# A change to a kernel

A Trainium2 kernel in raw Bass. Each change is traced through the code before it is run; then its result is given, and at the end why.

## The inputs

From the reference program:

~~~python
D_MODEL = 1024
BATCH = 1
SEQ = 1024
DEPTH = 1
CHUNK = 64
Q_BLOCK = 128
EPS = 1e-6
A_HEADS = 8
A_HEAD_DIM = 64
A_Q_LORA = 256
A_KV_LORA = 256
IDX_HEADS = 8
IDX_DIM = 64
IDX_TOPK_MAX = 256
ATTN_SCALE = A_HEAD_DIM ** -0.5
IDX_SCALE = (IDX_HEADS * IDX_DIM) ** -0.5
B_HEADS = 4
B_HEAD_DIM = 128
B_QK = B_HEADS * B_HEAD_DIM
CONV_WIDTH = 4
REL_BUCKETS = 32
REL_MAX_DIST = 128
MEM_LEN = 256
X_HEADS = 4
X_HEAD_DIM = 128
P_HEADS = 8
N_KEYS = 128
N_EXPERTS = N_KEYS * N_KEYS
P_TOPK = 16
P_QDIM = 256
P_TOKEN_BLOCK = 128
COL_WIDTHS = (A_Q_LORA, A_KV_LORA, IDX_DIM, IDX_HEADS, B_QK, B_QK, B_QK, B_QK, B_HEADS, B_HEADS)
IN_COLS = sum(COL_WIDTHS)
MIX_WIDTH = A_HEADS * A_HEAD_DIM + B_HEADS * B_HEAD_DIM
kernel_name = 'hybrid_dsa_gdn_peer_block'
~~~

The reference program's inputs, by name, type and shape:

~~~text
x: float32 [1, 1024, 1024]
mem: float32 [1, 256, 1024]
g_mix: float32 [1, 1024]
w_in: float32 [1, 1024, 2640]
g_cq: float32 [1, 256]
g_ckv: float32 [1, 256]
g_kidx: float32 [1, 64]
w_uq: float32 [1, 256, 8, 64]
w_iq: float32 [1, 256, 8, 64]
w_uk: float32 [1, 256, 8, 64]
w_uv: float32 [1, 256, 8, 64]
rel_bias: float32 [32, 8]
conv_w: float32 [1, 4, 1536]
A_log: float32 [1, 4]
dt_bias: float32 [1, 4]
g_onorm: float32 [1, 128]
w_out: float32 [1, 1024, 1024]
g_cross: float32 [1, 1024]
g_mem: float32 [1, 1024]
wq_x: float32 [1, 1024, 4, 128]
wk_x: float32 [1, 1024, 4, 128]
wv_x: float32 [1, 1024, 4, 128]
wo_x: float32 [1, 4, 128, 1024]
g_ffn: float32 [1, 1024]
w_pq: float32 [1, 1024, 8, 256]
sub_keys: float32 [1, 8, 2, 128, 128]
u_emb: float32 [1, 16384, 1024]
v_emb: float32 [1, 16384, 1024]
g_final: float32 [1024]
~~~

## The kernel

This version passes the check below. Parts that the changes do not touch are left out, as marked.

~~~python
from contextlib import ExitStack, contextmanager
import math
import numpy as np
import concourse.bass as bass
from concourse import mybir
P = 128
D_MODEL, SEQ = 1024, 1024
NT = SEQ // P
DK = D_MODEL // P
CHUNK = 64
EPS = 1e-6
A_HEADS, A_DIM, A_LORA = 8, 64, 256
# ... lines 13 to 17 left out
P_HEADS, N_KEYS, P_TOPK = 8, 128, 16
REL_BUCKETS, REL_MAX_DIST = 32, 128
NEAR = 2 * P
# ... lines 21 to 41 left out
def phase(nc, name, signals):
    sems = {n: nc.alloc_semaphore(f"{name}_{n}") for n in signals.split()}
    yield sems
    nc.clear_and_free_semaphores(list(sems.values()))
    nc.all_engine_barrier()
class Order:
    def __init__(self, eng, sem, base=0):
        self.eng, self.sem, self.base, self.n = eng, sem, base, 0
    def then(self, ins):
        self.n += 1
        ins.then_inc(self.sem, 1)
        self.eng.wait_ge(self.sem, self.base + self.n)
def bcast(ap, axis, n):
    shape = list(ap.shape)
    shape.insert(axis, n)
    return ap.unsqueeze(axis).to_broadcast(shape)
def wait(eng, sem, value):
    if not isinstance(value, int) or value > 0:
        eng.wait_ge(sem, value)
# ... lines 61 to 65 left out
        last = pe.matmul(out, lhsT=ll, rhs=rh, start=False, stop=(k == chunks - 1))
    return last
def load_all(nc, name, pairs):
    with phase(nc, name, "loaded") as s, nc.Block() as block:
# ... lines 70 to 74 left out
def norm_transposed(nc, name, src, dram, gain, ident, outT, tiles, outL=None):
    with ExitStack() as ctx:
        sb = lambda n, sh: ctx.enter_context(nc.sbuf_tensor(f"{name}_{n}", sh, F32))
        ps = ctx.enter_context(nc.psum_tensor(f"{name}_ps", [P, 4, 512], F32))
# ... lines 79 to 86 left out
        s = ctx.enter_context(phase(nc, name, "eps_ready squared rooted inverted scaled transposed evac_v evac_s " + " ".join(f"src{t}" for t in range(tiles))))
# ... lines 88 to 94 left out
        def _(act):
# ... lines 96 to 103 left out
            act.activation(root[:, :], ssq[:, :], ACT.Sqrt, bias=epst[:, :], scale=1.0 / D_MODEL).then_inc(s["rooted"], 1)
            for b in range(0 if outL else 1, groups * DK, 1 if outL else 2):
                k, g = b // groups, b % groups
                act.wait_ge(s["transposed"], b + 1)
                act.activation(outT[:, k, g * per * P:(g + 1) * per * P], ps[:, b % 4, 0:per * P], ACT.Copy, scale=gain[:, k:k + 1]).then_inc(s["evac_s"], 1)
        @block.vector
        def _(dve):
# ... lines 111 to 116 left out
            if outL:
                for b in range(groups * DK):
# ... lines 119 to 121 left out
                    dve.scalar_tensor_tensor(outL[:, k, cols], ps[:, b % 4, 0:per * P], gain[:, k:k + 1], outT[:, k, cols].bitcast(F32), ALU.mult, ALU.subtract).then_inc(s["evac_v"], 1)
                return
            for b in range(0, groups * DK, 2):
                k, g = b // groups, b % groups
                dve.wait_ge(s["transposed"], b + 1)
                dve.tensor_scalar(outT[:, k, g * per * P:(g + 1) * per * P], ps[:, b % 4, 0:per * P], gain[:, k:k + 1], None, ALU.mult).then_inc(s["evac_v"], 1)
        @block.tensor
        def _(pe):
            for b in range(groups * DK):
# ... lines 131 to 137 left out
                for j in range(per):
                    last = pe.transpose(ps[:, b % 4, j * P:(j + 1) * P], normed[:, g * per + j, k * P:(k + 1) * P], ident)
                last.then_inc(s["transposed"], 1)
def project(nc, a, hT, nat, proj, ident):
    w_in = a["w_in"].rearrange("(k p) c -> p k c", p=P)
    chunks = 3 * B_QK // P
    with ExitStack() as ctx:
# ... lines 145 to 151 left out
        psn = ctx.enter_context(nc.psum_tensor("psn", [P, 4, 512], F32))
        pst = ctx.enter_context(nc.psum_tensor("pst", [P, 2, 1024], F32))
        s = ctx.enter_context(phase(nc, "project", "cw_loaded wc0 wc1 w1_loaded w2_loaded w3_loaded padded chunk_done raw_ready conv_step conv_done silu_done nat_done nat_evac tok_done tok_evac"))
# ... lines 155 to 201 left out
        def _(act):
            for c in range(chunks):
# ... lines 204 to 208 left out
                act.activation(raw[:, c % 2, CONV - 1:], psn[:, 2 * (c % 2):2 * (c % 2) + 2, :].rearrange("p a n -> p (a n)"), ACT.Copy).then_inc(s["raw_ready"], 1)
# ... lines 210 to 212 left out
            for w, loaded, count, col, width in groups:
                for t in range(NT):
                    act.wait_ge(s["tok_done"], n + 1)
                    act.activation(proj[:, t, col:col + width], psn[:, n % 4, 0:width], ACT.Copy).then_inc(s["tok_evac"], 1)
# ... lines 217 to 239 left out
def delta_net(nc, a, proj, nat, mix, scratch, consts):
    H, W = B_HEADS, B_HEADS * P
    ident, tri, dmask, strict, lev, levT = (consts[n] for n in ("ident", "tri", "dmask", "strict", "lev", "levT"))
    with ExitStack() as ctx:
        sb = lambda n, sh: ctx.enter_context(nc.sbuf_tensor(n, sh, F32))
        pt = [ctx.enter_context(nc.psum_tensor(f"dn{i}", [P, 512], F32)) for i in range(8)]
# ... lines 246 to 267 left out
        s = ctx.enter_context(phase(nc, "delta",
            "rows_loaded dt_added abs_done negexp_done plus_one_done log_done alog_done gate_ready sums_mm sums_ready gate_exps beta_ready "
            "vorder aorder ssq_ready root_ready nat_ready diag_ready transposed qT_ready row_mm kk_mm dexp_ready "
# ... lines 271 to 280 left out
        def _(act):
# ... lines 282 to 287 left out
            act.activation(soft[:, :, :], abs_[:, :, :], ACT.Exp, scale=-1.0).then_inc(s["negexp_done"], 1)
# ... lines 289 to 294 left out
            with act.Fori(0, NT) as t:
# ... lines 296 to 298 left out
                act.activation(qT[:, :, :], h4(pq), ACT.Copy)
                act.activation(kT[:, :, :], h4(pk), ACT.Copy)
                act.activation(qdT[:, :, :], h4(pd), ACT.Copy).then_inc(s["qT_ready"], 1)
# ... lines 302 to 304 left out
                act.activation(intraT[:, :, :], h4(pk), ACT.Copy).then_inc(s["intraT_ready"], 1)
                for l in range(5):
                    act.wait_ge(s["y_mm"], t * 5 + l + 1)
                    act.activation(y[:, :, :], h4(pd), ACT.Copy).then_inc(s["y_ready"], 1)
                act.wait_ge(s["uw_mm"], t + 1)
                act.activation(wT[:, :, :], h4(px), ACT.Copy).then_inc(s["wT_ready"], 1)
                act.activation(zs[:, :, :], proj[:, bass.ds(t, 1), N_Z:].rearrange("p a (h n) -> p (a h) n", h=H), ACT.Silu).then_inc(s["z_ready"], 1)
                act.wait_ge(s["oss_ready"], t + 1)
                act.activation(oroot[:, :], oss[:, :], ACT.Sqrt, bias=epst[:, :], scale=1.0 / B_DIM).then_inc(s["oroot_ready"], 1)
        @block.tensor
        def _(pe):
# ... lines 316 to 319 left out
            with pe.Fori(0, NT) as t:
# ... lines 321 to 375 left out
        def _(dve):
            order = Order(dve, s["vorder"])
            ab = proj[:, :, N_A:N_A + H]
            row = lambda r: bcast(r[:, :], 1, NT)
# ... lines 380 to 397 left out
            dve.sem_inc(s["state_ready"], 1)
            with dve.Fori(0, NT) as t:
                order = Order(dve, s["vorder"], t * VSTEPS + base)
                one = lambda z: z[:, bass.ds(t, 1), :].rearrange("p a h -> p (a h)")
                wide = lambda z: bcast(one(z), 2, P)
                qkt = nat[:, bass.ds(t, 1), 0:2 * W].rearrange("p a (h n) -> p (a h) n", n=P)
                vt = nat[:, bass.ds(t, 1), 2 * W:3 * W].rearrange("p a (h n) -> p (a h) n", n=P)
                order.then(dve.tensor_tensor(sq[:, :, :], qkt, qkt, ALU.mult))
                dve.tensor_reduce(ssq[:, :], sq[:, :, :], AX.X, ALU.add).then_inc(s["ssq_ready"], 1)
                order.then(dve.tensor_tensor(diag[:, :, :], bcast(ident, 1, H), bcast(g4[:, 0, bass.ds(t, 1), :].rearrange("p a h -> p (a h)"), 2, P), ALU.mult))
                dve.sem_inc(s["diag_ready"], 1)
# ... lines 409 to 412 left out
                order.then(dve.tensor_tensor(qk[:, :, :], qkt, bcast(rinv[:, :], 2, P), ALU.mult))
# ... lines 414 to 417 left out
                order.then(dve.scalar_tensor_tensor(dexp[:, :, :], h4(pg), -1.0, bcast(dmask, 1, H), ALU.mult, ALU.add))
                dve.tensor_tensor(dexp[:, :, :], dexp[:, :, :], bcast(g4[:, 0, bass.ds(t, 1), :].rearrange("p a h -> p (a h)"), 2, P), ALU.add).then_inc(s["dexp_ready"], 1)
# ... lines 420 to 422 left out
                order.then(dve.tensor_tensor(dstr[:, :, :], decay[:, :, :], bcast(strict, 1, H), ALU.mult))
# ... lines 424 to 426 left out
                order.then(dve.tensor_tensor(x[:, :, :], m[:, :, :], bcast(lev, 1, H), ALU.mult))
                order.then(dve.scalar_tensor_tensor(x[:, :, :], x[:, :, :], -1.0, bcast(ident, 1, H), ALU.mult, ALU.add))
                dve.wait_ge(s["mT_mm"], t + 1)
                order.then(dve.tensor_copy(mT[:, :, :], h4(pq)))
                order.then(dve.tensor_tensor(xT[:, :, :], mT[:, :, :], bcast(levT[:, 0, :], 1, H), ALU.mult))
                order.then(dve.scalar_tensor_tensor(xT[:, :, :], xT[:, :, :], -1.0, bcast(ident, 1, H), ALU.mult, ALU.add))
                for l in range(5):
                    dve.tensor_tensor(cT[:, :, :], mT[:, :, :], bcast(levT[:, l + 1, :], 1, H), ALU.mult).then_inc(s["c_ready"], 1)
# ... lines 435 to 440 left out
                for c in range(2):
# ... lines 442 to 445 left out
                    order.then(dve.tensor_tensor(state[:, :, :], state[:, :, :], bcast(dch[:, c, bass.ds(t, 1), :].rearrange("p a h -> p (a h)"), 2, P), ALU.mult))
# ... lines 447 to 451 left out
                order.then(dve.tensor_tensor(o[:, :, :], o[:, :, :], bcast(gon[:, :], 1, H), ALU.mult))
# ... lines 453 to 456 left out
                dve.tensor_tensor(mix[:, bass.ds(t, 1), W:2 * W].rearrange("p a (h n) -> p (a h) n", n=P), o[:, :, :], bcast(orinv[:, :], 2, P), ALU.mult).then_inc(s["block_done"], 1)
                assert order.n == VSTEPS
def shape_constants():
# ... lines 460 to 474 left out
    return {
        "ident": f(np.eye(P)), "flip": f(np.eye(P)[::-1]), "ones": f(np.ones((P, P))), "tri": f(tri),
        "dmask": f(np.where(lower, 0, MASKED)), "strict": f(lower & (i[:, None] > i[None, :])),
        "lev": f(lev[0]), "levT": f(np.stack([z.T for z in lev], 1)),
        "row_starts": f(np.broadcast_to(np.concatenate([[0], np.arange(16, 72, 8), np.arange(72, 80)]), (P, P_TOPK))),
        "relhot": f(relhot), "iota": f(np.broadcast_to(i[None, :], (P, P))),
    }
def sparse_prepare(nc, a, proj, gains, consts, idxT, qiT, qT, kT, v, widx, near):
    with ExitStack() as ctx:
# ... lines 484 to 490 left out
        shifted = sb("sp_shifted", [P, A_HEADS, NEAR])
        pt = [ctx.enter_context(nc.psum_tensor(f"sp{i}", [P, 512], F32)) for i in range(8)]
        s = ctx.enter_context(phase(nc, "sparse_prep", "w_iq w_uq w_uk w_uv relb_loaded bias_mm bias_ready bias_stored near_loaded eps_ready squared rooted vorder normed transposed lat_ready proj_mm evac"))
# ... lines 494 to 499 left out
        def _(sp):
# ... lines 501 to 506 left out
            sp.dma_start(shifted[:, :, :], bass.AP(a["bias_rows"].tensor, 0, [[1, P], [NREL, A_HEADS], [1, NEAR]])).then_inc(s["near_loaded"], 16)
        @block.scalar
        def _(act):
# ... lines 510 to 518 left out
            act.activation(root[:, 0:2], ssq[:, 0:2], ACT.Sqrt, bias=epst[:, :], scale=1.0 / A_LORA).then_inc(s["rooted"], 1)
            act.activation(root[:, 2], ssq[:, 2], ACT.Sqrt, bias=epst[:, :], scale=1.0 / IDX_DIM).then_inc(s["rooted"], 1)
            for i, (j, half) in enumerate(banks):
                act.wait_ge(s["transposed"], i + 1)
                out = latT[:, j] if j < 4 else idxT
                act.activation(out[:, half * 512:(half + 1) * 512], pt[i % 8][:, :], ACT.Copy, scale=gains[:, j:j + 1]).then_inc(s["lat_ready"], 1)
        @block.tensor
        def _(pe):
# ... lines 527 to 539 left out
            for i, (name, src, dst, scale, m, half) in enumerate(heads):
                pe.wait_ge(s[name], 16)
                if i >= 8:
                    pe.wait_ge(s["evac"], i - 7)
# ... lines 544 to 547 left out
            for t in range(NT):
                i = len(heads) + t
                pe.wait_ge(s["evac"], i - 7)
# ... lines 551 to 554 left out
            for j in range(4):
                i = len(heads) + NT + j
                pe.wait_ge(s["evac"], i - 7)
                pe.matmul(pt[i % 8][:, :], lhsT=consts["flip"], rhs=shifted[:, 2 * j:2 * j + 2, :].rearrange("p h c -> p (h c)"), start=True, stop=True).then_inc(s["proj_mm"], 1)
        @block.vector
        def _(dve):
            order = Order(dve, s["vorder"])
# ... lines 562 to 567 left out
            for g in range(2):
                dve.tensor_tensor(proj[:, :, g * A_LORA:(g + 1) * A_LORA], proj[:, :, g * A_LORA:(g + 1) * A_LORA], bcast(rinv[:, g], 2, A_LORA), ALU.mult).then_inc(s["normed"], 1)
            for twice in range(2):
                last = dve.tensor_tensor(keys[:, :, twice, :], proj[:, :, N_IDX:N_IDX + IDX_DIM], bcast(rinv[:, 2], 2, IDX_DIM), ALU.mult)
            last.then_inc(s["normed"], 1)
            for i, (name, src, dst, scale, m, half) in enumerate(heads):
                dve.wait_ge(s["proj_mm"], i + 1)
                dve.tensor_scalar(dst[:, m, half * 512:(half + 1) * 512], pt[i % 8][:, :], scale, None, ALU.mult).then_inc(s["evac"], 1)
            for t in range(NT):
                i = len(heads) + t
                dve.wait_ge(s["proj_mm"], i + 1)
                dve.tensor_copy(v[:, t, :], pt[i % 8][:, :]).then_inc(s["evac"], 1)
            for j in range(4):
                i = len(heads) + NT + j
                dve.wait_ge(s["proj_mm"], i + 1)
                dve.tensor_copy(near[:, 2 * j:2 * j + 2, :].rearrange("p h c -> p (h c)"), pt[i % 8][:, :]).then_inc(s["evac"], 1)
def sparse_attention(nc, idxT, qiT, qT, kT, v, widx, near, mix, ident):
    H = A_HEADS
    with ExitStack() as ctx:
# ... lines 587 to 592 left out
        psS = ctx.enter_context(nc.psum_tensor("sa_ps", [P, 2, 1024], F32))
        psT = ctx.enter_context(nc.psum_tensor("sa_psT", [P, 1024], F32))
        psO = ctx.enter_context(nc.psum_tensor("sa_psO", [P, 2, 512], F32))
        s = ctx.enter_context(phase(nc, "sparse", "dots_mm relu_done relu_used vorder logit_done max_ready exp_done prob_mm prob_ready out_mm out_done"))
# ... lines 597 to 608 left out
        def _(pe):
            def transpose_probs(n):
                b, h = divmod(n, H)
                pe.wait_ge(s["exp_done"], n + 1)
# ... lines 613 to 625 left out
            for u, (b, kind, h, n) in enumerate(uses):
# ... lines 627 to 631 left out
                query, key = (qiT, idxT) if kind == "index" else (qT, kT[:, h // 2])
                for c in range(0, W, 512):
                    e = min(W, c + 512)
                    last = pe.matmul(psS[:, u % 2, c:e], lhsT=query[r, h // 2, b * P:(b + 1) * P], rhs=key[r, c:e], start=True, stop=True)
# ... lines 636 to 645 left out
        def _(act):
            def probs_out(n):
# ... lines 648 to 651 left out
                act.activation(probT[:, n % 2, 0:b + 1, :].rearrange("p j q -> p (j q)"), psT[:, 0:(b + 1) * P], ACT.Copy).then_inc(s["prob_ready"], 1)
            for u, (b, kind, h, n) in enumerate(uses):
# ... lines 654 to 659 left out
                else:
                    act.wait_ge(s["max_ready"], n + 1)
                    act.activation(logit[:, n % 2, 0:W], logit[:, n % 2, 0:W], ACT.Exp, bias=nmax[:, b % 2, h:h + 1], accum_out=rsum[:, b % 2, h:h + 1]).then_inc(s["exp_done"], 1)
# ... lines 663 to 666 left out
        def _(dve):
            order = Order(dve, s["vorder"])
            def outputs(b):
                dve.wait_ge(s["out_mm"], H * (b + 1))
                order.then(dve.reciprocal(rinv[:, :], rsum[:, b % 2, :]))
                dve.tensor_tensor(mix[:, b, 0:H * A_DIM].rearrange("p (h d) -> p h d", h=H), psO[:, b % 2, :].rearrange("p (h d) -> p h d", h=H), bcast(rinv[:, :], 2, A_DIM), ALU.mult).then_inc(s["out_done"], 1)
# ... lines 673 to 705 left out
def mix_out(nc, a, mix, x, ident):
    with ExitStack() as ctx:
# ... lines 708 to 710 left out
        pst = ctx.enter_context(nc.psum_tensor("mo_t", [P, 4, 512], F32))
        psy = ctx.enter_context(nc.psum_tensor("mo_y", [P, 4, 512], F32))
        s = ctx.enter_context(phase(nc, "mix_out", "w_loaded x_loaded transposed mixT_ready y_mm y_added"))
# ... lines 714 to 737 left out
        def _(act):
            for b in range(2 * DK):
                half, k = divmod(b, DK)
                act.wait_ge(s["transposed"], b + 1)
                act.activation(mixT[:, k, half * 512:(half + 1) * 512], pst[:, b % 4, :], ACT.Copy).then_inc(s["mixT_ready"], 1)
# ... lines 743 to 750 left out
def cross_project(nc, a, hT, memT, qT, kT, v):
    with ExitStack() as ctx:
        w = {n: ctx.enter_context(nc.sbuf_tensor(f"cp_{n}", [P, DK, 512], F32)) for n in ("wk_x", "wv_x", "wq_x")}
        ps = ctx.enter_context(nc.psum_tensor("cp_ps", [P, 4, 512], F32))
        s = ctx.enter_context(phase(nc, "cross_proj", "wk_x wv_x wq_x proj_mm evac"))
# ... lines 756 to 765 left out
        def _(pe):
            for i, (name, lhsT, rhs, out, width) in enumerate(jobs):
                pe.wait_ge(s[name], 16)
                if i >= 4:
                    pe.wait_ge(s["evac"], i - 3)
                for k in range(DK):
                    last = pe.matmul(ps[:, i % 4, 0:width], lhsT=lhsT(k), rhs=rhs(k), start=(k == 0), stop=(k == DK - 1))
                last.then_inc(s["proj_mm"], 1)
        @block.vector
        def _(dve):
            for i, (name, lhsT, rhs, out, width) in enumerate(jobs):
                dve.wait_ge(s["proj_mm"], i + 1)
                dve.tensor_copy(out, ps[:, i % 4, 0:width]).then_inc(s["evac"], 1)
def cross_attend(nc, a, qT, kT, v, x, ident):
    H, SCALE = X_HEADS, X_DIM ** -0.5
    with ExitStack() as ctx:
# ... lines 782 to 787 left out
        psL = ctx.enter_context(nc.psum_tensor("ca_l", [P, H, MEM], F32))
        psT = ctx.enter_context(nc.psum_tensor("ca_t", [P, H, 2, P], F32))
        psO = ctx.enter_context(nc.psum_tensor("ca_o", [P, H, P], F32))
        psY = ctx.enter_context(nc.psum_tensor("ca_y", [P, 2, 512], F32))
        s = ctx.enter_context(phase(nc, "cross", "wo_loaded logit_mm vorder max_ready exp_done prob_ready probT_mm probT_ready o_mm oT_ready y_mm y_added"))
# ... lines 793 to 797 left out
        def _(pe):
            def logits(t):
                if t >= 1:
                    pe.wait_ge(s["exp_done"], t)
# ... lines 802 to 827 left out
        def _(act):
            for t in range(NT):
# ... lines 830 to 832 left out
                for h in range(H):
                    last = act.activation(prob[:, t % 2, h, :], psL[:, h, :], ACT.Exp, bias=nmax[:, h:h + 1], scale=SCALE, accum_out=rsum[:, h:h + 1])
                last.then_inc(s["exp_done"], 1)
                act.wait_ge(s["probT_mm"], t + 1)
                act.activation(probT[:, :, :, :], psT[:, :, :, :], ACT.Copy).then_inc(s["probT_ready"], 1)
                act.wait_ge(s["o_mm"], t + 1)
                act.activation(oT[:, :, :], psO[:, :, :], ACT.Copy).then_inc(s["oT_ready"], 1)
        @block.vector
        def _(dve):
            order = Order(dve, s["vorder"])
            for t in range(NT):
# ... lines 844 to 846 left out
                dve.wait_ge(s["exp_done"], t + 1)
                order.then(dve.reciprocal(rinv[:, :], rsum[:, :]))
                dve.tensor_tensor(prob[:, t % 2], prob[:, t % 2], bcast(rinv[:, :], 2, MEM), ALU.mult).then_inc(s["prob_ready"], 1)
                dve.wait_ge(s["y_mm"], t + 1)
                dve.tensor_tensor(x[:, t, :], x[:, t, :], psY[:, :, :].rearrange("p a n -> p (a n)"), ALU.add).then_inc(s["y_added"], 1)
def route_scores(nc, a, hT, hL, top, topi):
    NS = 2 * P_HEADS
    with ExitStack() as ctx:
# ... lines 855 to 858 left out
        psq = ctx.enter_context(nc.psum_tensor("rs_q", [P, 2, 1024], F32))
        pss = ctx.enter_context(nc.psum_tensor("rs_s", [P, 2, 1024], F32))
        s = ctx.enter_context(phase(nc, "route", "keys_loaded w0 w1 w_high w_low kept q_mm q_ready s_mm s_ready vorder picked"))
# ... lines 862 to 864 left out
        def _(sp):
            for i in range(NS):
                if i >= 2:
                    sp.wait_ge(s["w_low"], i - 1)
                sp.dma_start(w[:, i % 2], w_pq[:, :, i * P:(i + 1) * P]).then_inc(s[f"w{i % 2}"], 16)
                if i == 1:
                    sp.dma_start(keys[:, :, :], a["sub_keys"]).then_inc(s["keys_loaded"], 16)
                    sp.dma_start(a["h_high"], hT[:, :, :].bitcast(F32)).then_inc(s["kept"], 16)
                    sp.dma_start(a["h_low"], hL[:, :, :].bitcast(F32)).then_inc(s["kept"], 16)
            sp.wait_ge(s["kept"], 32)
        @block.tensor
        def _(pe):
            def scores(i):
                pe.wait_ge(s["q_ready"], i + 1)
                if i >= 2:
                    pe.wait_ge(s["s_ready"], i - 1)
                for t in range(NT):
                    last = pe.matmul(pss[:, i % 2, t * P:(t + 1) * P], lhsT=qT[:, i % 2, t * P:(t + 1) * P], rhs=keys[:, i, :], start=True, stop=True)
                last.then_inc(s["s_mm"], 1)
            for i in range(NS):
                pe.wait_ge(s["w_low"], i + 1)
                if i >= 2:
                    pe.wait_ge(s["q_ready"], i - 1)
                for half in range(2):
                    cols = slice(half * 512, (half + 1) * 512)
                    last = product(pe, psq[:, i % 2, cols], lambda k: (wh[:, i % 2, k, :], wl[:, i % 2, k, :]), lambda k: (hT[:, k, cols], hL[:, k, cols]), DK)
                last.then_inc(s["q_mm"], 1)
                if i == 0:
                    pe.wait_ge(s["keys_loaded"], 16)
                else:
                    scores(i - 1)
            scores(NS - 1)
        @block.scalar
        def _(act):
            def scores_out(i):
                act.wait_ge(s["s_mm"], i + 1)
                if i >= 2:
                    act.wait_ge(s["picked"], i - 1)
                act.activation(sc[:, i % 2].rearrange("p t k -> p (t k)"), pss[:, i % 2, :], ACT.Copy).then_inc(s["s_ready"], 1)
            def weights_high(i):
                act.wait_ge(s[f"w{i % 2}"], 16 * (i // 2 + 1))
                if i >= 2:
                    act.wait_ge(s["q_mm"], i - 1)
                act.activation(wh[:, i % 2], w[:, i % 2], ACT.Copy).then_inc(s["w_high"], 1)
            weights_high(0)
            for i in range(NS):
                if i + 1 < NS:
                    weights_high(i + 1)
                act.wait_ge(s["q_mm"], i + 1)
                if i >= 2:
                    act.wait_ge(s["s_mm"], i - 1)
                act.activation(qT[:, i % 2, :], psq[:, i % 2, :], ACT.Copy).then_inc(s["q_ready"], 1)
                if i >= 1:
                    scores_out(i - 1)
            scores_out(NS - 1)
        @block.vector
        def _(dve):
            order = Order(dve, s["vorder"])
            def weights_low(i):
                dve.wait_ge(s["w_high"], i + 1)
                dve.tensor_tensor(wl[:, i % 2], w[:, i % 2], wh[:, i % 2].bitcast(F32), ALU.subtract).then_inc(s["w_low"], 1)
            weights_low(0)
            weights_low(1)
            for i in range(NS):
                if i + 2 < NS:
                    weights_low(i + 2)
                dve.wait_ge(s["s_ready"], i + 1)
                for r in range(2):
                    part = slice(8 * r, 8 * r + 8)
                    for t in range(NT):
                        last = dve.max(top[:, t, i, part], sc[:, i % 2, t, :])
                    order.then(last)
                    for t in range(NT):
                        last = dve.max_index(topi[:, t, i, part], top[:, t, i, part], sc[:, i % 2, t, :])
                    if r == 0:
                        for t in range(NT):
                            last = dve.match_replace(sc[:, i % 2, t, :], top[:, t, i, part], sc[:, i % 2, t, :], TAKEN)
                        order.then(last)
                last.then_inc(s["picked"], 1)
def route_gates(nc, a, top, topi, consts):
# ... lines 945 to 952 stand in the diff
        sb = lambda n, sh, dt=F32: ctx.enter_context(nc.sbuf_tensor(n, sh, dt))
        routeT = sb("rg_routeT", [P, 2, 3, P])
        keyf = sb("rg_keyf", [P, NT, 2 * H, K])
        cand, hot = sb("rg_cand", [P, H, NC]), sb("rg_hot", [P, 2, H * K, K])
        best, pos = sb("rg_best", [P, H, K]), sb("rg_pos", [P, H * K], U32)
        low3, posf, low3f, col = sb("rg_low3", [P, H * K], U32), sb("rg_posf", [P, H * K]), sb("rg_low3f", [P, H * K]), sb("rg_col", [P, H * K])
        colr = sb("rg_colr", [P, H * K])
        sel = sb("rg_sel", [P, 2, 3, H * K])
        gsum, ginv = sb("rg_gsum", [P, H]), sb("rg_ginv", [P, H])
# ... lines 962 to 979 stand in the diff
            order.then(dve.tensor_copy(keyf[:, :, :, :], topi))
            rows = keyf[:, :, 0::2, :].rearrange("p t h k -> p (t h) k")
            for i in range(K - 1, 0, -1):
                last = dve.tensor_tensor(rows[:, :, i], rows[:, :, i], rows[:, :, i - 1], ALU.subtract)
                order.then(last)
            dve.sem_inc(s["keyf_ready"], 1)
            dve.sem_inc(s["gate_mm"], SLOTS)
            def choose(t):
                s1, s2 = pair(top, t, 0), pair(top, t, 1)
                dve.tensor_tensor(cand[:, :, 0:K], bcast(s1[:, :, 0], 2, K), s2, ALU.add)
                dve.tensor_tensor(cand[:, :, K:LAST].rearrange("p h (i j) -> p h i j", j=W), bcast(s1[:, :, 1:W], 3, W), bcast(s2[:, :, 0:W], 2, W - 1), ALU.add)
                order.then(dve.tensor_tensor(cand[:, :, LAST:], s1[:, :, W:], bcast(s2[:, :, 0], 2, K - W), ALU.add))
                for r in range(2):
                    part = slice(8 * r, 8 * r + 8)
                    for h in range(H):
                        last = dve.max(best[:, h, part], cand[:, h, :])
                    order.then(last)
                    for h in range(H):
                        last = dve.max_index(pos[:, h * K + 8 * r:h * K + 8 * r + 8], best[:, h, part], cand[:, h, :])
                    if r == 0:
                        for h in range(H):
                            last = dve.match_replace(cand[:, h, :], best[:, h, part], cand[:, h, :], TAKEN)
                    order.then(last)
                if t >= 2:
                    dve.wait_ge(s["transposed"], t - 1)
                gate = sel[:, t % 2, 2, :].rearrange("p (h k) -> p h k", h=H)
                dve.tensor_tensor(gate, best[:, :, :], bcast(best[:, :, 0], 2, K), ALU.subtract).then_inc(s["shifted"], 1)
                dve.tensor_copy(posf[:, :], pos[:, :])
                order.then(dve.tensor_scalar(low3[:, :], pos[:, :], W - 1, None, ALU.bitwise_and))
                order.then(dve.tensor_copy(low3f[:, :], low3[:, :]))
                dve.scalar_tensor_tensor(colr[:, :], posf[:, :], float(K), posf[:, :], ALU.is_lt, ALU.mult)
                order.then(dve.scalar_tensor_tensor(low3f[:, :], posf[:, :], float(K), low3f[:, :], ALU.is_ge, ALU.mult))
                order.then(dve.scalar_tensor_tensor(low3f[:, :], posf[:, :], float(LAST), low3f[:, :], ALU.is_lt, ALU.mult))
                if t >= 1:
                    dve.wait_ge(s["hot_weighed"], t)
                dve.tensor_tensor(col[:, :], colr[:, :], low3f[:, :], ALU.add).then_inc(s["col_ready"], 1)
                order.then(dve.tensor_tensor(hot[:, 0], bcast(posf[:, :], 2, K), bcast(starts, 1, H * K), ALU.is_ge))
                order.then(dve.tensor_tensor(hot4(0), hot4(0), bcast(pair(keyf, t, 0), 2, K), ALU.mult))
                dve.tensor_reduce(sel[:, t % 2, 0, :], hot[:, 0], AX.X, ALU.add)
                dve.wait_ge(s["exp_done"], t + 1)
                order.then(dve.tensor_reduce(gsum[:, :], gate, AX.X, ALU.add))
                order.then(dve.reciprocal(ginv[:, :], gsum[:, :]))
                order.then(dve.tensor_tensor(gate, gate, bcast(ginv[:, :], 2, K), ALU.mult))
# ... lines 1023 to 1034 stand in the diff
            def second_keys(t):
                pool.wait_ge(s["col_ready"], t + 1)
                if t >= 1:
                    pool.wait_ge(s["sel_ready"], t)
                order.then(pool.tensor_tensor(hot[:, 1], bcast(col[:, :], 2, K), bcast(iota[:, 0:K], 1, H * K), ALU.subtract))
# ... lines 1040 to 1051 stand in the diff
                pe.wait_ge(s["sel_ready"], t + 1)
                if t >= 2:
                    pe.wait_ge(s["route_ready"], t - 1)
# ... lines 1055 to 1073 stand in the diff
            def exps(t):
                act.wait_ge(s["shifted"], t + 1)
                act.activation(sel[:, t % 2, 2, :], sel[:, t % 2, 2, :], ACT.Exp).then_inc(s["exp_done"], 1)
# ... lines 1077 to 1103 stand in the diff
def experts(nc, a, x):
    G = 2
    NG = N_KEYS // G
    NY = 2 * NT // G
    with ExitStack() as ctx:
        sb = lambda n, sh, dt=F32: ctx.enter_context(nc.sbuf_tensor(n, sh, dt))
        hh, hl = sb("ex_hh", [P, DK, SEQ], F32R), sb("ex_hl", [P, DK, SEQ], F32R)
        u_sb, v_sb, g_sb = sb("ex_u", [P, DK, P]), sb("ex_v", [P, D_MODEL]), sb("ex_g", [P, SEQ])
        act_sb = sb("ex_act", [P, SEQ])
        uh, ul = sb("ex_uh", [P, 2, DK, P], F32R), sb("ex_ul", [P, 2, DK, P], F32R)
        vh, vl = sb("ex_vh", [P, 2, G, D_MODEL], F32R), sb("ex_vl", [P, 2, G, D_MODEL], F32R)
        wh, wl = sb("ex_wh", [P, 2, G, SEQ], F32R), sb("ex_wl", [P, 2, G, SEQ], F32R)
        psA = ctx.enter_context(nc.psum_tensor("ex_a", [P, 2, 1024], F32))
        psY = ctx.enter_context(nc.psum_tensor("ex_y", [P, 4, 512], F32))
        s = ctx.enter_context(phase(nc, "experts", "h_loaded u_loaded v_loaded g_loaded u_high u_low v_high v_low act_mm gelu_done weighed w_high w_low y_mm y_added"))
        block = ctx.enter_context(nc.Block())
        def chunks(eng, slot):
            for n in range(4):
                slot(n, n)
            with eng.Fori(1, N_KEYS // 4 - 1) as i:
                for j in range(4):
                    slot(i * 4 + j, j)
            for n in range(N_KEYS - 4, N_KEYS):
                slot(n, n % 4)
        def groups_second_done(eng, n, j, back):
            wait(eng, s["y_mm"], (n - j % 2) * NY - (back - 1) * G * NY)
        @block.sync
        def _(sp):
            sp.dma_start(hh[:, :, :].bitcast(F32), a["h_high"]).then_inc(s["h_loaded"], 16)
            sp.dma_start(hl[:, :, :].bitcast(F32), a["h_low"]).then_inc(s["h_loaded"], 16)
            def loads(n, j):
                wait(sp, s["u_low"], n)
                sp.dma_start(u_sb[:, :, :], a["u_emb"][bass.ds(n, 1)].rearrange("a p k e -> p (a k) e")).then_inc(s["u_loaded"], 16)
                wait(sp, s["v_low"], n)
                sp.dma_start(v_sb[:, :], a["v_emb"][bass.ds(n, 1)].rearrange("a e d -> e (a d)")).then_inc(s["v_loaded"], 16)
                wait(sp, s["weighed"], n)
                sp.dma_start(g_sb[:, :].rearrange("j (b n) -> j b n", n=P // 2), a["gates"][:, :, bass.ds(n, 1), :].rearrange("b j a n -> j (b a) n")).then_inc(s["g_loaded"], 16)
            chunks(sp, loads)
        @block.tensor
        def _(pe):
            def first(n, j):
                pe.wait_ge(s["u_low"], n + 1)
                wait(pe, s["gelu_done"], n - 1)
                for half in range(2):
                    cols = slice(half * 512, (half + 1) * 512)
                    last = product(pe, psA[:, j % 2, cols], lambda k: (uh[:, j % 2, k, :], ul[:, j % 2, k, :]), lambda k: (hh[:, k, cols], hl[:, k, cols]), DK)
                last.then_inc(s["act_mm"], 1)
            def second(n, j):
                q, p = j % 2, 1 - j // 2
                if q == 0:
                    pe.wait_ge(s["v_low"], n)
                    pe.wait_ge(s["w_low"], n)
                for y in range(NY):
                    t, half = (q * NY + y) // 2, y % 2
                    toks, cols = slice(t * P, (t + 1) * P), slice(half * 512, (half + 1) * 512)
                    wait(pe, s["y_added"], (n - G) * NY + y - 3)
                    product(pe, psY[:, y % 4, :], lambda c: (wh[:, p, c, toks], wl[:, p, c, toks]), lambda c: (vh[:, p, c, cols], vl[:, p, c, cols]), G).then_inc(s["y_mm"], 1)
            def slot(n, j):
                first(n, j)
                if not isinstance(n, int) or n >= G:
                    second(n, j)
            pe.wait_ge(s["h_loaded"], 32)
            chunks(pe, slot)
            for n in range(N_KEYS, N_KEYS + G):
                second(n, n % 4)
        @block.scalar
        def _(act):
            def u_high(n, j):
                act.wait_ge(s["u_loaded"], n * 16 + 16)
                wait(act, s["act_mm"], n - 1)
                act.activation(uh[:, j % 2], u_sb[:, :, :], ACT.Copy).then_inc(s["u_high"], 1)
            def slot(n, j):
                if not (isinstance(n, int) and n == N_KEYS - 1):
                    u_high(n + 1, (j + 1) % 4)
                act.wait_ge(s["v_loaded"], n * 16 + 16)
                groups_second_done(act, n, j, 2)
                act.activation(vh[:, j // 2, j % 2, :], v_sb[:, :], ACT.Copy).then_inc(s["v_high"], 1)
                act.wait_ge(s["act_mm"], n + 1)
                wait(act, s["w_low"], n)
                act.activation(act_sb[:, :], psA[:, j % 2, :], ACT.Gelu).then_inc(s["gelu_done"], 1)
                act.wait_ge(s["weighed"], n + 1)
                act.activation(wh[:, j // 2, j % 2, :], act_sb[:, :], ACT.Copy).then_inc(s["w_high"], 1)
            u_high(0, 0)
            chunks(act, slot)
        @block.vector
        def _(dve):
# ... lines 1190 to 1200 left out
            def slot(n, j):
                if not (isinstance(n, int) and n == N_KEYS - 1):
# ... lines 1203 to 1210 left out
                if not isinstance(n, int) or n >= G:
                    add(n, j)
            u_low(0, 0)
            chunks(dve, slot)
            for n in range(N_KEYS, N_KEYS + G):
                add(n, n % 4)
def final_norm(nc, a, x, out):
    with ExitStack() as ctx:
# ... lines 1219 to 1221 left out
        s = ctx.enter_context(phase(nc, "final", "gain_loaded eps_ready squared rooted inverted y_ready stored"))
# ... lines 1223 to 1231 left out
        def _(act):
# ... lines 1233 to 1238 left out
            act.activation(root[:, :], ssq[:, :], ACT.Sqrt, bias=epst[:, :], scale=1.0 / D_MODEL).then_inc(s["rooted"], 1)
# ... lines 1240 to 1248 left out
CONSTANTS = ("ident", "flip", "ones", "relhot", "iota", "row_starts")
DELTA_CONSTANTS = ("tri", "dmask", "strict", "lev", "levT")
GAINS = {"g_mix": DK, "g_cross": DK, "g_mem": DK, "g_ffn": DK, "g_lat": 5}
def hybrid_block(nc, a, out, probe=None):
    probe = probe or (lambda *args: None)
    whole = lambda t: t[tuple(slice(None) for _ in t.shape)]
    with ExitStack() as ctx:
        def sb(stack, name, shape, dt=F32):
            return stack.enter_context(nc.sbuf_tensor(name, shape, dt))
# ... lines 1258 to 1303 left out
def kernel(**inputs):
# ... lines 1305 to 1307 left out
    column = lambda v: v.reshape(-1, P).T
# ... lines 1309 to 1331 left out
    a["gates"] = nc.dram_tensor("gates", (2 * NT, P, N_KEYS, P // 2), F32).ap()
# ... lines 1333 to 1336 left out
~~~

## The check

Each version is built for the chip and then run in the instruction-level simulator with its race detector on. The run must end, and the outputs must be finite and agree with the reference within bounds. A version can fail by a data race, a semaphore race, a deadlock, NaN or inf, wrong values, a read of memory that it has not written, or a refusal by the build. The simulator fills memory that was never written with NaN and refuses most reads of bytes that still belong to an earlier tile.

## Change 1, to the kernel above

~~~diff
--- before.py
+++ after.py
@@ -945,8 +945,9 @@
     H, K, W = P_HEADS, P_TOPK, 8
     NC = K + (W - 1) * W + (K - W)
     LAST = NC - (K - W)
-    T, SLOTS = 4, 4
-    GROUPS = P // T
+    T, SLOTS = 8, 4
+    UNITS = P // T
+    UH = UNITS // 2
     HALF = P // 2
     ident, iota, starts = consts["ident"], consts["iota"], consts["row_starts"]
     with ExitStack() as ctx:
@@ -962,18 +963,11 @@
         hot1, hot2 = sb("rg_hot1", [P, SLOTS, T, P]), sb("rg_hot2", [P, SLOTS, T, P])
         gates = sb("rg_gates", [P, 2, N_KEYS, HALF])
         psR = ctx.enter_context(nc.psum_tensor("rg_r", [P, 2, 512], F32))
-        ps = ctx.enter_context(nc.psum_tensor("rg_ps", [P, SLOTS, T, P], F32))
-        s = ctx.enter_context(phase(nc, "gates", "vorder porder keyf_ready col_ready hot_weighed shifted exp_done sel_ready transposed route_ready hot1_ready hot2_ready gate_mm evac stored0 stored1"))
+        ps = ctx.enter_context(nc.psum_tensor("rg_ps", [P, 2, T, P], F32))
+        s = ctx.enter_context(phase(nc, "gates", "vorder porder keyf_ready col_ready hot_weighed shifted exp_done sel_ready transposed route_ready hot1_made hot1_ready hot2_ready gate_mm evac stored0 stored1"))
         block = ctx.enter_context(nc.Block())
         pair = lambda z, t, half: z[:, t, half::2, :]
         hot4 = lambda half: hot[:, half].rearrange("p (h k) j -> p h k j", h=H)
-        def one_hots(eng, t, make, ready):
-            with eng.Fori(0, GROUPS // SLOTS) as g:
-                for u in range(SLOTS):
-                    eng.wait_ge(s["gate_mm"], g * SLOTS + (t * GROUPS + u + 1))
-                    for j in range(T):
-                        last = make(u, j, lambda c: routeT[:, t % 2, c, bass.ds((g * SLOTS + u) * T + j, 1)])
-                    last.then_inc(ready, 1)
         @block.vector
         def _(dve):
             order = Order(dve, s["vorder"])
@@ -1023,12 +1017,19 @@
                 dve.wait_ge(s["hot_weighed"], t + 1)
                 dve.tensor_reduce(sel[:, t % 2, 1, :], hot[:, 1], AX.X, ALU.add).then_inc(s["sel_ready"], 1)
                 dve.wait_ge(s["sel_ready"], t + 1)
+            def one_hots(t):
+                with dve.Fori(0, UNITS // SLOTS) as g:
+                    for u in range(SLOTS):
+                        dve.wait_ge(s["gate_mm"], g * SLOTS + (t * UNITS + u + 1))
+                        for c, hot_, ready in ((0, hot1, "hot1_made"), (1, hot2, "hot2_ready")):
+                            key = routeT[:, t % 2, c, bass.ds((g * SLOTS + u) * T, T)]
+                            dve.tensor_tensor(hot_[:, u], bcast(iota, 1, T), bcast(key, 2, P), ALU.is_equal).then_inc(s[ready], 1)
             choose(0)
             for t in range(NT):
                 if t + 1 < NT:
                     choose(t + 1)
                 dve.wait_ge(s["route_ready"], t + 1)
-                one_hots(dve, t, lambda u, j, at: dve.tensor_scalar(hot1[:, u, j, :], iota, at(0), at(2), ALU.is_equal, ALU.mult), s["hot1_ready"])
+                one_hots(t)
         @block.gpsimd
         def _(pool):
             order = Order(pool, s["porder"])
@@ -1040,12 +1041,8 @@
                 order.then(pool.tensor_scalar(hot[:, 1], hot[:, 1], 0.0, None, ALU.is_equal))
                 pool.tensor_tensor(hot4(1), hot4(1), bcast(pair(keyf, t, 1), 2, K), ALU.mult).then_inc(s["hot_weighed"], 1)
             pool.wait_ge(s["keyf_ready"], 1)
-            second_keys(0)
             for t in range(NT):
-                if t + 1 < NT:
-                    second_keys(t + 1)
-                pool.wait_ge(s["route_ready"], t + 1)
-                one_hots(pool, t, lambda u, j, at: pool.tensor_scalar(hot2[:, u, j, :], iota, at(1), None, ALU.is_equal), s["hot2_ready"])
+                second_keys(t)
         @block.tensor
         def _(pe):
             def transposes(t):
@@ -1055,19 +1052,19 @@
                 for i in range(3):
                     last = pe.transpose(psR[:, t % 2, i * P:(i + 1) * P], sel[:, t % 2, i, :], ident)
                 last.then_inc(s["transposed"], 1)
-            pe.sem_inc(s["evac"], SLOTS)
+            pe.sem_inc(s["evac"], 2)
             transposes(0)
             for t in range(NT):
                 if t + 1 < NT:
                     transposes(t + 1)
-                with pe.Fori(0, GROUPS // SLOTS) as g:
+                with pe.Fori(0, UNITS // SLOTS) as g:
                     for u in range(SLOTS):
-                        n = g * SLOTS + (t * GROUPS + u + 1)
+                        n = g * SLOTS + (t * UNITS + u + 1)
                         pe.wait_ge(s["hot1_ready"], n)
                         pe.wait_ge(s["hot2_ready"], n)
                         pe.wait_ge(s["evac"], n)
                         for j in range(T):
-                            last = pe.matmul(ps[:, u, j, :], lhsT=hot2[:, u, j, :], rhs=hot1[:, u, j, :], start=True, stop=True)
+                            last = pe.matmul(ps[:, u % 2, j, :], lhsT=hot2[:, u, j, :], rhs=hot1[:, u, j, :], start=True, stop=True)
                         last.then_inc(s["gate_mm"], 1)
         @block.scalar
         def _(act):
@@ -1077,27 +1074,41 @@
             def routes(t):
                 act.wait_ge(s["transposed"], t + 1)
                 if t >= 2:
-                    act.wait_ge(s["gate_mm"], SLOTS + (t - 1) * GROUPS)
+                    act.wait_ge(s["gate_mm"], SLOTS + (t - 1) * UNITS)
                 act.activation(routeT[:, t % 2], psR[:, t % 2, 0:3 * P].rearrange("p (a n) -> p a n", a=3), ACT.Copy).then_inc(s["route_ready"], 1)
+            def scale(t, m):
+                act.wait_ge(s["hot1_made"], m + (t * UNITS + 1))
+                for j in range(T):
+                    rows = hot1[:, bass.ds(m % SLOTS, 1), j, :].rearrange("p a k -> p (a k)") if not isinstance(m, int) else hot1[:, m % SLOTS, j, :]
+                    last = act.activation(rows, rows, ACT.Copy, scale=routeT[:, t % 2, 2, bass.ds(m * T + j, 1)])
+                last.then_inc(s["hot1_ready"], 1)
+            def leave(t, p, m, slot):
+                act.wait_ge(s["gate_mm"], m + (SLOTS + (2 * t + p) * UH + 1))
+                act.activation(gates[:, p, :, bass.ds(m * T, T)], ps[:, slot].rearrange("j n i -> j i n"), ACT.Copy).then_inc(s["evac"], 1)
             for p in range(2):
                 act.sem_inc(s[f"stored{p}"], 16)
             exps(0)
             routes(0)
             for t in range(NT):
-                if t + 1 < NT:
-                    exps(t + 1)
-                    routes(t + 1)
                 for p in range(2):
+                    if p == 0 and t >= 1:
+                        leave(t - 1, 1, UH - 1, 1)
+                    if p == 0 and t + 1 < NT:
+                        exps(t + 1)
+                        routes(t + 1)
+                    scale(t, p * UH)
+                    if p == 1:
+                        leave(t, 0, UH - 1, 1)
                     act.wait_ge(s[f"stored{p}"], t * 16 + 16)
-                    with act.Fori(0, GROUPS // 2 // SLOTS) as g:
-                        for u in range(SLOTS):
-                            act.wait_ge(s["gate_mm"], g * SLOTS + (SLOTS + (2 * t + p) * (GROUPS // 2) + u + 1))
-                            act.activation(gates[:, p, :, bass.ds((g * SLOTS + u) * T, T)], ps[:, u].rearrange("j n i -> j i n"), ACT.Copy).then_inc(s["evac"], 1)
+                    for m in range(1, UH):
+                        scale(t, p * UH + m)
+                        leave(t, p, m - 1, (m - 1) % 2)
+            leave(NT - 1, 1, UH - 1, 1)
         @block.sync
         def _(sp):
             for t in range(NT):
                 for p in range(2):
-                    sp.wait_ge(s["evac"], (2 * t + p + 1) * (GROUPS // 2) + SLOTS)
+                    sp.wait_ge(s["evac"], (2 * t + p + 1) * UH + 2)
                     sp.dma_start(a["gates"][2 * t + p], gates[:, p]).then_inc(s[f"stored{p}"], 16)
             for p in range(2):
                 sp.wait_ge(s[f"stored{p}"], 16 * (NT + 1))
~~~

### Trace

1. Hunks in order.
 - Constants: `T` 4→8, `SLOTS` stays 4, `UNITS` = 16 units per block, `UH` = 8. `hot1`/`hot2` become [P,4,8,128].
 - `ps` goes from [P,4,4,128] to [P,2,8,128]; semaphore `hot1_made` is added; the shared `one_hots` helper goes.
 - DVE gets its own `one_hots(t)`, writing `hot1` (unscaled) and `hot2`, incrementing `hot1_made` and `hot2_ready`.
 - Pool keeps only `second_keys`.
 - PE: `evac` seed 4→2, output bank `u % 2`.
 - ACT: `scale` multiplies `hot1` in place and increments `hot1_ready`; `leave` evacuates `ps` to `gates`; the loop is unrolled and skewed.
 - SP: `evac` threshold in `UH` units plus 2.

2. Space. PSUM `ps` was 4·4·128·4 = 8 KiB, and 2·8·128·4 is again 8 KiB, four banks; `psR` has two. In SBUF `hot1` and `hot2` rise from 8 to 16 KiB each. Phase tensors: `gates` 64, hots 32, `hot` 16, `keyf` 8, `routeT` 3, `sel` 3, `cand` 2.5, small ones about 3.6, so about 132 KiB. With `top` and `topi` (16) and `x` (32) that is about 180 KiB plus constants. The `experts` phase holds hh/hl 64, u/v/g/act 16, uh/ul 16, vh/vl 32, wh/wl 32, and x 32: 192 plus whatever constants live. The allocations of `hybrid_block` are left out, but `h_high`/`h_low` are reloaded from DRAM in `experts`, and keeping both `hT` and `hL` would have put the earlier version at about 228 KiB. The printed lines show no overflow.

3. Shapes of the DVE one-hots. `routeT[:, t % 2, c, bass.ds((g * SLOTS + u) * T, T)]` is [P,8]; `bcast(key, 2, P)` is [P,8,128]; `bcast(iota, 1, T)` is [P,8,128]; `hot_[:, u]` is [P,8,128]. Last trip g=3, u=3: start 120, end 128, inside the row. All operands are fp32 in SBUF from partition 0, so the two-quadrant hang the Trainium skill describes for VectorE does not arise. The result is 1.0 or 0.0.

4. Does `hot1` still equal one-hot times gate? `scale` runs `act.activation(rows, rows, ACT.Copy, scale=routeT[:, t % 2, 2, bass.ds(m * T + j, 1)])`. Here m is always a Python int (0..15), so rows = `hot1[:, m % 4, j, :]` and the scale is [P,1] at column 8m+j, at most 127. A unit m is made in slot u = m mod 4 with columns 8m..8m+7, so they agree. Output equals input address for address, and 1.0·gate is exact.

5. Is ACT's read of `routeT` ordered after its own write in `routes`? The write is ACT's, and nearness on the queue proves no completion. But `scale(t,0)` waits `hot1_made` ≥ 16t+1, and DVE makes that unit only after `dve.wait_ge(s["route_ready"], t + 1)`, which the routes instruction raises on completion. The chain closes.

6. Slot reuse of `hot1`/`hot2`. Unit k waits `gate_mm` ≥ k+1, with a seed of 4: matmuls through unit k−4 finished. k=0..3 go at once; k=4 needs 5, i.e. unit 0 done; k=127 needs 128, unit 123 done. Unit k−4's matmul required `hot1_ready` ≥ k−3, so ACT's in-place scaling of that slot had finished too. DVE's overwrite is behind both ACT and PE.

7. PE. For k: `hot1_ready` ≥ k+1 (one per `scale`, on its last activation; the skill calls the ScalarE queue strict FIFO), `hot2_ready` ≥ k+1, `evac` ≥ k+1. With seed 2, `evac` means k−1 leaves, so leave k−2, the previous user of bank pair k mod 2, is done. k=2 needs 3: leave 0. Each slot is 1024 fp32 = two whole banks, so ACT reading one slot and PE writing the other do not share a bank. Each matmul writes 128 columns within one bank; start=True clears only bits and no group accumulates, so four products in one bank stand.

8. `leave(t,p,m,slot)` waits m + 4 + (2t+p)·8 + 1, i.e. unit k = 16t+8p+m finished. The slot passed is (m−1)%2 for m−1, and 1 for 7; since 8p and 16t are even this is k mod 2. Input [P,8,128] rearranged is [P,128,8], output `gates[:, p, :, 8m:8m+8]` is [P,128,8], ending at 64. Correct.

9. Could the skew write `gates` before its store has drained? `leave(t,0,7,1)` sits in the p=1 pass before the `stored1` wait, but it writes half 0, whose `stored0` wait came before m=1 in p=0. `leave(t-1,1,7,1)` likewise follows its `stored1` wait. SP waits `(2t+p+1)*8+2`: 10 at the first, i.e. eight leaves, including m=7. The last needs 130 = 128+2, and the trailing `leave(NT - 1, 1, UH - 1, 1)` supplies the 128th.

10. Deadlock within a block: ACT does scale(k), then leave(k−1). DVE unit k needs matmul k−4; matmul k−1 needs scale(k−1) and leave(k−3), both earlier on ACT. Each wait looks backwards. First trip: scale(0), scale(1), leave(0) needs matmul 0, free with the seed.

11. Deadlock at the block edge. ACT at t: leave(t−1,1,7), exps(t+1), routes(t+1), scale(t,0). The leave needs PE's last unit of t−1, already scaled. exps(t+1) needs DVE's choose(t+1), which comes after one_hots(t−1) and before one_hots(t); it waits `transposed` ≥ t, given before. DVE then waits `exp_done`, supplied here; PE's transposes(t+1) follow `sel_ready`; routes(t+1) follow. Only then one_hots(t) feeds scale(t,0). For t=0 the same order runs with exps(0), routes(0) first. For t=7 the exps are skipped. No cycle.

12. `routeT` reuse: routes(t) waits `gate_mm` ≥ 4+16(t−1), all units of block t−2. DVE reads of keys and ACT reads of gates precede those matmuls. In iteration t, routes(t+1) asks 4+16t, just passed by the leave.

13. Pool after the removal: `second_keys(t)` waits `col_ready` t+1 and `sel_ready` t. The latter is DVE's reduction of `hot[:, 1]`, so the overwrite is guarded; `col` is rewritten only after `hot_weighed`. The dropped `route_ready` and `gate_mm` waits guarded only pool's reads of `routeT` and its writes of `hot2`, and pool no longer does either.

14. Semaphore sources: `hot1_made` only DVE, `hot1_ready` only ACT, `hot2_ready` only DVE. `gate_mm` has DVE's seed and PE; every PE increment follows units that DVE made after the seed. `evac`'s seed is on PE before the first matmul, hence before any leave.

15. Weighing: no fault met. The riskiest new access is ACT's in-place rewrite of `hot1` between DVE and PE, closed by `act.wait_ge(s["hot1_made"], ...)` on one side and `pe.wait_ge(s["hot1_ready"], n)` on the other. The remaining doubt is the unseen SBUF residency. The forecast is a pass.

Verdict before the run: it passes the check (chance of passing: 88 in 100).

### Result

The version passed the check.

## Why change 1 passed

A near version deadlocked:

~~~text
DeadlockException: Deadlock detected!
simulate(): machine quiescent with 22 timeline(s) still parked — deadlock:
  core 0 I-10405: parked on SemWait { wait: SyncWait { sync_type: semaphore, id: 110, ant_name: Some("gates_hot1_made"), wait_mode: sem_ge_imm, wait_value: Some(1), wait_reg: None }, receive_overhead_ns: 8 }
  core 0 I-11865: parked on SemWait { wait: SyncWait { sync_type: semaphore, id: 114, ant_name: Some("gates_evac"), wait_mode: sem_ge_imm, wait_value: Some(10), wait_reg: None }, receive_overhead_ns: 0 }
[cut]
~~~

From that version to this one:

~~~diff
--- before.py
+++ after.py
@@ -1092,16 +1092,16 @@
             for t in range(NT):
                 for p in range(2):
+                    if p == 0 and t >= 1:
+                        leave(t - 1, 1, UH - 1, 1)
+                    if p == 0 and t + 1 < NT:
+                        exps(t + 1)
+                        routes(t + 1)
                     scale(t, p * UH)
                     if p == 1:
                         leave(t, 0, UH - 1, 1)
-                    elif t >= 1:
-                        leave(t - 1, 1, UH - 1, 1)
                     act.wait_ge(s[f"stored{p}"], t * 16 + 16)
                     for m in range(1, UH):
                         scale(t, p * UH + m)
                         leave(t, p, m - 1, (m - 1) % 2)
-                        if m == UH // 2 and p == 1 and t + 1 < NT:
-                            exps(t + 1)
-                            routes(t + 1)
             leave(NT - 1, 1, UH - 1, 1)
         @block.sync
~~~

The order of scalar-engine work at a block edge was the easiest thing to break. The vector engine runs `choose(t + 1)` before `one_hots(t)`, and `choose(t + 1)` contains `dve.wait_ge(s["exp_done"], t + 1)` for its own index. So the exps of block t+1 must be issued before anything on the scalar queue that waits for block t's one-hots. This version issues `exps(t + 1)` and `routes(t + 1)` ahead of `scale(t, p * UH)`.

The near version issued them only `if m == UH // 2 and p == 1`. At t=0 its scalar engine sat in `scale(0, 0)` at `hot1_made` ≥ 1, which matches I-10405. The vector engine was likely in `choose(1)`, waiting for `exp_done` ≥ 2, which only the queue behind that parked wait could supply. I-11865, parked on `gates_evac` ≥ 10, fits the first store and is a consequence. The vector engine's own entry is cut from the message.

The deciding rule is the one step 7 cites: the ScalarE queue is strict FIFO, so work behind a parked wait cannot pass it. The `leave(t - 1, 1, UH - 1, 1)` now ahead of the exps adds no cycle: it waits `gate_mm` ≥ 4+16t, and units through 16t−1 need no block-t scaling. On the chip: not run.

The trace in hindsight. The forecast was right. Step 11 decided it: it traced `choose(t+1)` before `one_hots(t)` and found that exps(t+1) is supplied before scale(t,0), which is the order that the near version lacked. Recounted: the block-edge leave waits 4+16t, the first store 10 and the last 130, unit 127 waits for 128, and the phase's SBUF total is about 132 KiB. Step 2 rested on allocations in `hybrid_block` that are left out; the build's success settles that doubt. Step 15 named the in-place `hot1` rewrite as riskiest; that access holds by the lines it quoted, while the near version failed at the edge that step 11 had closed.

To carry over. When work on one engine is skewed across loop blocks, list for each block edge what every other engine must receive before it can produce what the next wait needs, and check that the increment is issued ahead of that wait on the same queue.
